# A change to a kernel

A Trainium2 kernel in raw Bass for eight cores. Each change is traced through the code before it is run; then its result is given, and at the end why.

## The inputs

From the reference program:

~~~python
D_MODEL = 1024
BATCH = 8
SEQ = 4096
DEPTH = 1
MEM_LEN = 256
N_MLSTM_HEADS = 4
MLSTM_HEAD_DIM = 128
MLSTM_WIDTH = N_MLSTM_HEADS * MLSTM_HEAD_DIM
CONV_WIDTH = 4
MLSTM_CHUNK = 128
N_DIFF_HEADS = 4
DIFF_QK_DIM = 64
DIFF_V_DIM = 2 * DIFF_QK_DIM
DIFF_WIDTH = N_DIFF_HEADS * DIFF_V_DIM
Q_BLOCK = 128
N_MEM_HEADS = 4
MEM_HEAD_DIM = 128
MEM_WIDTH = N_MEM_HEADS * MEM_HEAD_DIM
MIX_WIDTH = MLSTM_WIDTH + DIFF_WIDTH + MEM_WIDTH
IN_WIDTHS = (MLSTM_WIDTH, MLSTM_WIDTH, MLSTM_WIDTH,
             2 * N_DIFF_HEADS * DIFF_QK_DIM, 2 * N_DIFF_HEADS * DIFF_QK_DIM, DIFF_WIDTH, DIFF_WIDTH,
             MEM_WIDTH, MEM_WIDTH)
IN_WIDTH = 4608
NORM_EPS = 1e-6
def setup_inputs(seed: int = 0) -> dict:
    key = jax.random.key(seed)
    ks = jax.random.split(key, 24)
    nrm = jax.random.normal
    f32 = jnp.float32
    H = N_MLSTM_HEADS
    b_i = 0.1 * nrm(ks[10], (DEPTH, H), f32)
    b_f = 3.0 + 3.0 * jax.random.uniform(ks[11], (DEPTH, H), f32)
    return {
        'x': nrm(ks[0], (BATCH, SEQ, D_MODEL), f32),
        'mem': nrm(ks[1], (BATCH, MEM_LEN, D_MODEL), f32),
        'norm_g': 1.0 + 0.02 * nrm(ks[2], (DEPTH, D_MODEL), f32),
        'w_in': nrm(ks[3], (DEPTH, D_MODEL, IN_WIDTH), f32) * D_MODEL ** -0.5,
        'conv_w': nrm(ks[4], (DEPTH, CONV_WIDTH, MLSTM_WIDTH), f32) * CONV_WIDTH ** -0.5,
        'conv_b': 0.01 * nrm(ks[5], (DEPTH, MLSTM_WIDTH), f32),
        'wq_m': nrm(ks[6], (DEPTH, H, MLSTM_HEAD_DIM, MLSTM_HEAD_DIM), f32) * MLSTM_HEAD_DIM ** -0.5,
        'wk_m': nrm(ks[7], (DEPTH, H, MLSTM_HEAD_DIM, MLSTM_HEAD_DIM), f32) * MLSTM_HEAD_DIM ** -0.5,
        'wv_m': nrm(ks[8], (DEPTH, H, MLSTM_HEAD_DIM, MLSTM_HEAD_DIM), f32) * MLSTM_HEAD_DIM ** -0.5,
        'w_if': nrm(ks[9], (DEPTH, 3 * MLSTM_WIDTH, 2 * H), f32) * (3 * MLSTM_WIDTH) ** -0.5,
        'b_if': jnp.concatenate([b_i, b_f], axis=-1),
        'mnorm_g': 1.0 + 0.02 * nrm(ks[12], (DEPTH, MLSTM_WIDTH), f32),
        'skip_m': 1.0 + 0.02 * nrm(ks[13], (DEPTH, MLSTM_WIDTH), f32),
        'lam_q1': 0.1 * nrm(ks[14], (DEPTH, DIFF_QK_DIM), f32),
        'lam_k1': 0.1 * nrm(ks[15], (DEPTH, DIFF_QK_DIM), f32),
        'lam_q2': 0.1 * nrm(ks[16], (DEPTH, DIFF_QK_DIM), f32),
        'lam_k2': 0.1 * nrm(ks[17], (DEPTH, DIFF_QK_DIM), f32),
        'dnorm_g': 1.0 + 0.02 * nrm(ks[18], (DEPTH, DIFF_WIDTH), f32),
        'mem_norm_g': 1.0 + 0.02 * nrm(ks[19], (DEPTH, D_MODEL), f32),
        'w_mem_kv': nrm(ks[20], (DEPTH, D_MODEL, 2 * MEM_WIDTH), f32) * D_MODEL ** -0.5,
        'w_out': nrm(ks[21], (DEPTH, MIX_WIDTH, D_MODEL), f32) * MIX_WIDTH ** -0.5,
        'final_g': 1.0 + 0.02 * nrm(ks[22], (D_MODEL,), f32),
    }
~~~

## The kernel

This version passes the check below. Parts that the changes do not touch are left out, as marked.

~~~python
import math
from contextlib import ExitStack
import numpy as np
import concourse.bass as bass
import concourse.mybir as mybir
from concourse.bass_utils import run_bass_kernel_spmd
F32 = mybir.dt.float32
BF16 = mybir.dt.bfloat16
AF = mybir.ActivationFunctionType
ALU = mybir.AluOpType
S_LEN = 4096
D = 1024
NT = 32
NB = 8
NH = 4
EPS = 1e-6
LN_SQRT_DH = 0.5 * math.log(128.0)
G_X, G_MEM, CONVW, CONVB, MG, SK, DG, BI, BFC = 0, 8, 16, 32, 36, 40, 44, 48, 49
def build_nc():
    nc = bass.Bass("TRN2", target_bir_lowering=False)
    def din(name, shape):
        return nc.dram_tensor(name, shape, F32, kind="ExternalInput").ap()
    x_d = din("x", [S_LEN, D])
    mem_d = din("mem", [256, D])
# ... lines 25 to 27 left out
    wq_d = din("wq", [4, 128, 128])
    wk_d = din("wk", [4, 128, 128])
    wv_d = din("wv", [4, 128, 128])
    wif_d = din("w_if", [1536, 8])
    cst_d = din("cst", [128, 512])
    par_d = din("par", [128, 320])
    fg_d = din("fg", [128, D])
    out_d = nc.dram_tensor("out", [S_LEN, D], F32, kind="ExternalOutput").ap()
    win_v = win_d.rearrange("(c p) f -> p c f", p=128)
    wkv_v = wkv_d.rearrange("(c p) f -> p c f", p=128)
    wout_v = wout_d.rearrange("(c p) f -> p c f", p=128)
    with ExitStack() as top:
        def sbuf(es, name, shape, dt):
            return es.enter_context(nc.sbuf_tensor(name, shape, dt))
        def sem(name):
            return top.enter_context(nc.semaphore(name))
        psw = top.enter_context(nc.psum_tensor("psw", [128, 4096], F32))
        ps = [psw[:, 512 * i:512 * (i + 1)] for i in range(8)]
        cstt = sbuf(top, "cstt", [128, 512], F32)
# ... lines 47 to 53 stand in the diff
        xmy = sbuf(top, "xmy", [128, 4, S_LEN + 4], BF16)
# ... lines 55 to 63 stand in the diff
        ycT = sbuf(top, "ycT", [128, 4, S_LEN], BF16)
# ... lines 65 to 182 stand in the diff
    m_w, m_halo, m_init = sem("m_w"), sem("m_halo"), sem("m_init")
# ... lines 184 to 197 stand in the diff
        if c < NT - 4:
            order += [(n, c + 4) for n in ("q", "kf")]
        if c < NT - 2:
            order += [(n, c + 2) for n in ("z", "o", "k", "v")]
        if c >= 1:
            order += [("y", c - 1)]
    order += [("y", NT - 1)]
    use = {kind: u for u, kind in enumerate(order)}
    def bank(kind):
        return ps[use[kind] % NR]
    def freed(kind):
        return m_free[use[kind] % NR]
    def nth(kind):
        return use[kind] // NR + 1
    with ExitStack() as es, nc.Block() as block:
        wqkv = sbuf(es, "wqkv", [128, 3, 4, 128], BF16)
        wif_bf = sbuf(es, "wif_bf", [128, 12, 8], BF16)
        mg = sbuf(es, "mg", [128, 2, 4, 8], BF16)
        xcv = sbuf(es, "xcv", [128, 4, S_LEN], BF16)
        gsc = sbuf(es, "gsc", [128, 1536], F32)
        tgb = [gsc[:, 512 * i:512 * (i + 1)].rearrange("p (h d) -> p h d", d=128) for i in range(3)]
        rows = gsc[:, 0:896].rearrange("p (i t) -> p i t", t=128)
        gsp = gsc[:, 896:1152].rearrange("p (i t) -> p i t", t=128)
        Gtok = gsc[:, 1152:1408].rearrange("p (c g) -> p c g", g=8)
        GIr, GFr, LF, Fp, U_, W2_, TH_ = [rows[:, i, :] for i in range(7)]
        colsb = sbuf(es, "colsb", [128, 8], F32)
        rowt = sbuf(es, "rowt", [1, 4, 128], F32)
        Ebc = sbuf(es, "Ebc", [128, 128], F32)
        Wt = sbuf(es, "Wt", [128, 2, 128], F32)
        qTb = [wm_bf[:, 4 * i:4 * i + 4, 0:512] for i in range(2)]
        kTb = [sbuf(es, "kT%d" % i, [128, 4, 512], BF16) for i in range(2)]
# ... lines 229 to 242 stand in the diff
        UPv = psw[:, 3072:4096].rearrange("p (h x) -> p h x", x=256)[:, :, 0:129]
        def col(i):
            return colsb[:, i:i + 1]
        def xcol(t0, n):
            return slice(CX + t0, CX + t0 + n)
        def tok(c):
            return slice(c * 128, (c + 1) * 128)
        def tin(c):
            return slice((c % 4) * 128, (c % 4 + 1) * 128)
        def den_of(c):
            return smb[c % 2][:, 0:4]
        def e2_of(c):
            return smb[c % 2][:, 4:8]
        def mv_of(c):
            return smb[c % 2][:, 48:56].rearrange("p (h t) -> p h t", t=2)
        def rstd_of(c):
# ... lines 259 to 273 stand in the diff
                                   in1=part[:, SK:SK + 4].unsqueeze(2).to_broadcast([128, 4, 128]), op=ALU.mult).then_inc(l_xs, 1)
            def weight_column(c):
                pool.wait_ge(g_v, 16)
                if c >= 3:
                    pool.wait_ge(l_ab, c - 2)
                pool.tensor_copy(out=V2b[c % 3][:, :, 128], in_=Wt[:, 0, 4 * c:4 * c + 4]).then_inc(l_wc, 1)
            def scale(c):
                pool.wait_ge(l_ag, 4 * c + 4)
# ... lines 282 to 284 left out
                pool.tensor_tensor(out=rstd_of(c), in0=mv_of(c)[:, :, 1], in1=e2_of(c), op=ALU.add).then_inc(l_rstd, 1)
                pool.wait_ge(l_rstd, 2 * c + 1)
                pool.tensor_tensor(out=rstd_of(c), in0=rstd_of(c), in1=mhalf[:], op=ALU.pow).then_inc(l_rstd, 1)
            def gate_out(c):
                z = ("z", 4 * (c // 4) + 3)
                pool.wait_ge(freed(z), nth(z))
                pool.wait_ge(freed(("y", c)), nth(("y", c)))
                pool.tensor_tensor(out=xmy[:, :, xcol(c * 128, 128)], in0=hsb[c % 3][:],
                                   in1=zsb[(c // 4) % 2][:, :, tin(c)], op=ALU.mult).then_inc(l_y, 1)
# ... lines 294 to 305 left out
        def _(pe):
            def take(kind):
                if nth(kind) > 1:
                    pe.wait_ge(freed(kind), nth(kind) - 1)
                return bank(kind)
            def ready(kind):
                pe.wait_ge(freed(kind), nth(kind))
            def project(kind, lhs, rhs):
# ... lines 314 to 316 left out
                m.then_inc(m_rot, 1)
            def front_block(b, h):
# ... lines 319 to 321 left out
                pe.matmul(o[:], lhsT=wqkv[:, 0, h, :], rhs=xcv[:, h, cols], start=True, stop=True,
                          skip_group_check=True).then_inc(m_rot, 1)
                o = take(("kf", 4 * b + h))
                pe.matmul(o[:], lhsT=wqkv[:, 1, h, :], rhs=xcv[:, h, cols], start=True, stop=True,
                          skip_group_check=True).then_inc(m_rot, 1)
            def front_chunk(c):
# ... lines 328 to 331 left out
                for n, j in (("k", 1), ("v", 2)):
                    o = take((n, c))
                    for h in range(4):
                        src = xcv[:, h, tok(c)] if j == 1 else xmy[:, h, xcol(c * 128, 128)]
                        m = pe.matmul(o[:, h * 128:(h + 1) * 128], lhsT=src, rhs=wqkv[:, j, h, :], start=True, stop=True,
                                      skip_group_check=True)
                    m.then_inc(m_rot, 1)
# ... lines 339 to 360 left out
            def attend(c):
# ... lines 362 to 366 left out
                else:
                    pe.wait_ge(m_init, 1)
                for h in range(4):
                    oc = slice((h % 2) * 256, (h % 2) * 256 + 129)
                    pe.matmul(AB[h // 2][:, oc], lhsT=sqkb[c % 2][:, h, :], rhs=V2b[c % 3][:, h, :], start=h % 2 == 0,
                              stop=False, skip_group_check=True)
                    m = pe.matmul(AB[h // 2][:, oc], lhsT=qTb[(c // 4) % 2][:, h, tin(c)], rhs=Cnbb[c % 2][:, h, :],
                                  start=False, stop=True, skip_group_check=True)
                m.then_inc(l_ab, 1)
            def back(c):
                o = take(("y", c))
                pe.wait_ge(l_ln, 4 * c + 4)
# ... lines 379 to 406 stand in the diff
                    t0 = b * 512 + tt * 128
                    for h in range(4):
                        pe.matmul(ps[3][:, tt * 8:(tt + 1) * 8], lhsT=xcv[:, h, t0:t0 + 128], rhs=mg[:, 0, h, :],
                                  start=h == 0, stop=False, skip_group_check=True)
# ... lines 411 to 420 stand in the diff
            pe.wait_ge(g_v, 1)
            pe.transpose(out=ps[4][:, 0:128], in_=gsp[:, 0, :], identity=ident)
# ... lines 423 to 428 stand in the diff
            pe.wait_ge(g_v, 8)
            pe.matmul(ps[4][0:1, 384:512], lhsT=rows[:, 4, 127:128], rhs=ident, start=True, stop=True,
                      skip_group_check=True).then_inc(g_p, 1)
            pe.wait_ge(g_v, 13)
            pe.matmul(ps[4][:, 257:258], lhsT=rowt[:, 1, :], rhs=ones_f[0:1, 0:1], start=True, stop=True,
                      skip_group_check=True).then_inc(g_p, 1)
            pe.matmul(ps[5][:, 0:128], lhsT=ones_f[0:1, :], rhs=rowt[:, 3, :], start=True, stop=True,
                      skip_group_check=True).then_inc(g_p, 1)
            pe.wait_ge(g_a, 5)
            for i in range(2):
                t = pe.transpose(out=ps[6][:, 128 * i:128 * (i + 1)], in_=rows[:, 5 + i, :], identity=ident)
# ... lines 440 to 453 left out
                    back(c - 1)
            back(NT - 1)
        @block.scalar
        def _(act):
            def evac(kind, out, func=AF.Copy, scale=1.0):
                act.wait_ge(m_rot, use[kind] + 1)
                act.activation(out=out, in_=bank(kind)[:], func=func, scale=scale).then_inc(freed(kind), 1)
            def silu_conv(b, h):
# ... lines 462 to 471 stand in the diff
                    act.copy(out=xmy[:, h, xcol(b * 512, 512)], in_=bank(("xm", n))[:])
                    if n >= 2:
                        act.wait_ge(m_xcv, n - 1)
                    act.activation(out=caccb[n % 2][:], in_=bank(("xm", n))[:], func=AF.Identity,
                                   scale=part[:, CONVW + 4 * h + 3:CONVW + 4 * h + 4],
                                   bias=part[:, CONVB + h:CONVB + h + 1]).then_inc(freed(("xm", n)), 1)
            silu_conv(NB - 1, 2)
            silu_conv(NB - 1, 3)
            def front_block(b, h):
# ... lines 481 to 484 left out
                evac(("q", 4 * b + h), qTb[p][:, h, :])
# ... lines 486 to 496 left out
            act.wait_ge(m_xcv, 4 * NB)
# ... lines 498 to 500 left out
            act.activation(out=LF, in_=GFr, func=AF.Exp, bias=col(0), scale=-1.0).then_inc(g_a, 1)
            act.wait_ge(g_a, 1)
            act.activation(out=LF, in_=LF, func=AF.Ln, bias=1.0).then_inc(g_a, 1)
# ... lines 504 to 506 left out
            act.activation(out=W2_, in_=GIr, func=AF.Exp, bias=col(3)).then_inc(g_a, 1)
            act.activation(out=TH_, in_=Fp, func=AF.Exp, bias=col(4)).then_inc(g_a, 1)
            def carry(c):
# ... lines 510 to 512 left out
                act.copy(out=Cnbb[c % 2][:], in_=Cn[:]).then_inc(l_cnb, 1)
            def norm(c):
                act.wait_ge(l_nmr, c + 1)
                for h in range(4):
                    act.activation(out=hsb[c % 3][:, h, :], in_=hsb[c % 3][:, h, :], func=AF.Identity,
                                   scale=smb[c % 2][:, 56 + h:57 + h], bias=smb[c % 2][:, 60 + h:61 + h]).then_inc(l_ln, 1)
# ... lines 519 to 521 left out
                if c + 1 < NT:
                    carry(c + 1)
                if c < NT - 4:
                    front_block(c // 4 + 1, c % 4)
                if c < NT - 2:
                    front_chunk(c + 2)
                if c >= 1:
                    norm(c - 1)
# ... lines 530 to 549 stand in the diff
                        if j >= 1:
                            dve.wait_ge(m_conv, 3 * n + j)
                        dve.scalar_tensor_tensor(out=ca[:], in0=xmy[:, h, xcol(b * 512 + j - 3, 512)],
                                                 scalar=part[:, CONVW + 4 * h + j:CONVW + 4 * h + j + 1], in1=ca[:],
                                                 op0=ALU.mult, op1=ALU.add).then_inc(m_conv, 1)
                if b >= 1:
                    gate_rows(b - 1)
            gate_rows(NB - 1)
            dve.wait_ge(m_gtok, NB)
# ... lines 559 to 561 left out
            dve.tensor_copy(out=rows[:, 0:2, :], in_=ps[4][:, 0:256].rearrange("p (a t) -> p a t", t=128)).then_inc(g_v, 1)
            dve.tensor_scalar(out=col(0), in0=part[:, BFC:BFC + 1], scalar1=-1.0, scalar2=None, op0=ALU.mult).then_inc(g_v, 1)
            dve.wait_ge(g_a, 2)
            dve.tensor_tensor_scan(out=Fp, data0=LF, data1=LF, initial=0.0, op0=ALU.add, op1=ALU.bypass).then_inc(g_v, 1)
            dve.wait_ge(g_p, 2)
            dve.tensor_copy(out=col(1), in_=ps[4][:, 256:257]).then_inc(g_v, 1)
            dve.wait_ge(g_v, 5)
            dve.tensor_scalar(out=Fp, in0=Fp, scalar1=col(1), scalar2=None, op0=ALU.add).then_inc(g_v, 1)
            dve.wait_ge(g_v, 6)
            dve.scalar_tensor_tensor(out=GIr, in0=GIr, scalar=part[:, BI:BI + 1], in1=Fp, op0=ALU.add, op1=ALU.add).then_inc(g_v, 1)
# ... lines 572 to 588 left out
            dve.tensor_scalar(out=col(3), in0=ps[4][:, 257:258], scalar1=-1.0, scalar2=-LN_SQRT_DH, op0=ALU.mult,
                              op1=ALU.add).then_inc(g_v, 1)
            dve.tensor_scalar(out=col(4), in0=ps[4][:, 257:258], scalar1=-1.0, scalar2=None, op0=ALU.mult).then_inc(g_v, 1)
# ... lines 592 to 594 left out
            dve.wait_ge(m_init, 1)
            def values(c):
                kind = ("v", c)
                dve.wait_ge(m_rot, use[kind] + 1)
                if c >= 3:
                    dve.wait_ge(l_ab, c - 2)
                dve.tensor_tensor(out=V2b[c % 3][:, :, 0:128], in0=bank(kind)[:].rearrange("p (h d) -> p h d", d=128),
                                  in1=Wt[:, 0, 4 * c:4 * c + 4].unsqueeze(2).to_broadcast([128, 4, 128]),
                                  op=ALU.mult).then_inc(freed(kind), 1)
            def mask(c):
# ... lines 605 to 607 left out
                dve.tensor_tensor(out=sqkb[c % 2][:], in0=ps[3][:].rearrange("p (h d) -> p h d", d=128),
                                  in1=triu.unsqueeze(1).to_broadcast([128, 4, 128]), op=ALU.mult).then_inc(l_mask, 1)
            def state(c):
# ... lines 611 to 615 left out
                dve.tensor_tensor(out=Cn[:], in0=Cn[:], in1=upv, op=ALU.add).then_inc(l_cadd, 1)
# ... lines 617 to 625 left out
            def outputs(c):
# ... lines 627 to 629 left out
                dve.wait_ge(freed(("o", c)), nth(("o", c)))
# ... lines 631 to 649 left out
            def back(c):
                kind = ("y", c)
                dve.wait_ge(m_rot, use[kind] + 1)
# ... lines 653 to 657 left out
                s.then_inc(freed(kind), 1)
# ... lines 659 to 675 left out
def diff_stage(nc, sbuf, sem, ps, psw, win_v, part, mask_bf, ident_bf, hT, ydT):
# ... lines 677 to 681 left out
    d_c, d_od, d_ss, d_pow, d_on, d_y = (sem("d_" + n) for n in ("c", "od", "ss", "pow", "on", "y"))
# ... lines 683 to 702 left out
    def bank(kind, i):
        return where[kind, i][1]
# ... lines 705 to 709 left out
    with ExitStack() as es, nc.Block() as block:
# ... lines 711 to 721 left out
        junk = j64[:].bitcast(BF16)
        smb = [sbuf(es, "dsm%d" % i, [128, 20], F32) for i in range(2)]
        mhalf = sbuf(es, "dmhalf", [128, 4], F32)
# ... lines 725 to 734 left out
        def ss(n):
            return smb[n % 2][:, 12:16]
# ... lines 737 to 739 left out
        def _(pool):
            def load(h):
                if h >= 2:
                    pool.wait_ge(d_rot, done("job", 32 * (h - 1) - 1))
                for j, off in enumerate((2048, 1536, 2560, 3072)):
                    pool.dma_start(out=wdb[h % 2][:, j, :, :],
                                   in_=win_v[:, :, off + h * 128:off + (h + 1) * 128]).then_inc(d_w[h % 2][j], 16)
            load(0)
            load(1)
            pool.memset(mhalf[:], -0.5)
            pool.memset(V1b[0][:, :, 128], 1.0)
            pool.memset(V1b[1][:, :, 128], 1.0).then_inc(d_init, 1)
            for n in range(32):
                pool.wait_ge(d_ss, 5 * n + 5)
                pool.tensor_tensor(out=rstd(n), in0=rstd(n), in1=mhalf[:], op=ALU.pow).then_inc(d_pow, 1)
                if n in (6, 14):
                    load(2 + n // 8)
        @block.tensor
        def _(pe):
            def take(kind, i):
                if nth(kind, i) > 1:
                    pe.wait_ge(d_rfree[bank(kind, i)], nth(kind, i) - 1)
                return ps[bank(kind, i)]
            def ready(kind, i):
                pe.wait_ge(d_rfree[bank(kind, i)], nth(kind, i))
# ... lines 765 to 832 left out
        def _(act):
            act.wait_ge(d_lam, 2)
            act.activation(out=lamt[:, 2:4], in_=lamt[:, 0:2], func=AF.Exp).then_inc(d_lam_a, 1)
            def gate(i):
                if JOBS[i][2] == 3:
                    act.wait_ge(d_rot, done("job", i))
                    if i >= 4:
                        act.wait_ge(d_rfree[bank("job", i - 4)], nth("job", i - 4))
                    act.activation(out=tz[:], in_=ps[bank("job", i)][:], func=AF.Tanh, scale=0.5).then_inc(d_z, 1)
            for i in range(NPRO):
                gate(i)
            for s in range(NS):
                f = cut(s)
                act.wait_ge(d_qk, s + 1)
                if s >= NP:
                    act.wait_ge(d_pv, s - NP + 1)
                act.activation(out=ptb[s % NP][:, :, f:512], in_=pair(s)[:, :, f:512], func=AF.Exp).then_inc(d_exp, 1)
                if s in JOB_AT:
                    gate(JOB_AT[s])
        @block.vector
        def _(dve):
# ... lines 854 to 960 left out
def cross_stage(nc, sbuf, sem, ps, psw, win_v, ident_bf, hT, kmT, vm1, ycT):
# ... lines 962 to 966 left out
    with ExitStack() as es, nc.Block() as block:
# ... lines 968 to 984 left out
        def _(pool):
            for h in range(NH):
                if h >= 2:
                    pool.wait_ge(c_pz, NB * (h - 1))
                for j, off in ((0, 3584), (1, 4096)):
                    pool.dma_start(out=wcb[h % 2][:, j, :, :],
                                   in_=win_v[:, :, off + h * 128:off + (h + 1) * 128]).then_inc(c_w[h % 2][j], 16)
        @block.tensor
        def _(pe):
            def project(n, j, o):
# ... lines 995 to 997 left out
                for c in range(8):
                    m = pe.matmul(o[:], lhsT=wcb[h % 2][:, j, c, :], rhs=hT[:, c, cols(n)], start=c == 0, stop=c == 7,
                                  skip_group_check=True)
# ... lines 1001 to 1017 left out
            def turn(n):
# ... lines 1019 to 1022 left out
                for t in range(4):
                    for k in range(2):
                        m = pe.transpose(out=o[:, k, t * 128:(t + 1) * 128], in_=pb[n % 2][:, t, k * 128:(k + 1) * 128],
                                         identity=ident_bf[:])
                m.then_inc(c_t, 1)
            def values(n):
# ... lines 1029 to 1031 left out
                for k in range(2):
                    m = pe.matmul(ps[7][:], lhsT=vm1[:, k, n // NB, :], rhs=pTb[n % 2][:, k, :], start=k == 0, stop=k == 1,
                                  skip_group_check=True)
# ... lines 1035 to 1047 left out
        def _(act):
            def exps(n):
                act.wait_ge(c_mx, n + 1)
                if n >= 2:
                    act.wait_ge(c_t, n - 1)
                for t in range(4):
                    act.activation(out=pb[n % 2][:, t, :], in_=sc(n)[:, t, :], func=AF.Exp, bias=nmax(n)[:, t:t + 1],
                                   accum_out=rowsum(n)[:, t:t + 1]).then_inc(c_exp, 1)
            def turned(n):
                act.wait_ge(c_t, n + 1)
                if n >= 2:
                    act.wait_ge(c_pv, n - 1)
                act.copy(out=pTb[n % 2][:].rearrange("p k q -> p (k q)"), in_=ps[6][:].bitcast(BF16)).then_inc(c_te, 1)
            def gate(n):
                act.wait_ge(c_pz, n + 1)
                if n >= 1:
                    act.wait_ge(c_ze, n)
                act.activation(out=thb[:], in_=ps[1][:], func=AF.Tanh, scale=0.5).then_inc(c_th, 1)
            for i in range(NU + 2):
                if i >= 2:
                    turned(i - 2)
                if 1 <= i <= NU:
                    exps(i - 1)
                if i < NU:
                    gate(i)
# ... lines 1073 to 1112 left out
def out_stage(nc, sbuf, sem, ps, wout_v, fg_d, x_d, out_d, hT, ymT, ydT, ycT):
    NXB, PF = 6, 4
# ... lines 1115 to 1123 left out
        xtb = [hf32[:, i * D:(i + 1) * D] for i in range(NXB)]
        fgt = hf32[:, NXB * D:(NXB + 1) * D]
        junk = sbuf(es, "junk4", [128, D], BF16)
# ... lines 1127 to 1129 left out
        def _(pool):
            for c in range(12):
                pool.dma_start(out=wout_bf[:, c, :], in_=wout_v[:, c, :]).then_inc(o_w, 16)
            pool.wait_ge(o_w, 192)
        @block.sync
        def _(sp):
            def load(i):
                if i >= NXB:
                    sp.wait_ge(o_st[i % NXB], 16 * (i // NXB))
                sp.dma_start(out=xtb[i % NXB], in_=x_d[i * 128:(i + 1) * 128, :]).then_inc(o_x[i % NXB], 16)
            sp.dma_start(out=fgt, in_=fg_d[:, :]).then_inc(o_fg, 16)
            for i in range(PF):
                load(i)
            for i in range(NT):
                if i + PF < NT:
                    load(i + PF)
                sp.wait_ge(o_fin, i + 1)
                sp.dma_start(out=out_d[i * 128:(i + 1) * 128, :], in_=xtb[i % NXB]).then_inc(o_st[i % NXB], 16)
            for i in range(NT - NXB, NT):
                sp.wait_ge(o_st[i % NXB], 16 * (i // NXB + 1))
        @block.tensor
        def _(pe):
            pe.wait_ge(o_w, 192)
            for i in range(NT):
                tcs = slice(i * 128, (i + 1) * 128)
                for half in range(2):
                    if i >= 4:
                        pe.wait_ge(o_add, 2 * (i - 4) + half + 1)
                    for ch, (src, h) in enumerate(ysrc):
                        m = pe.matmul(ps[2 * (i % 4) + half][:], lhsT=src[:, h, tcs], rhs=wout_bf[:, ch, half * 512:(half + 1) * 512],
                                      start=ch == 0, stop=ch == 11, skip_group_check=True)
                    m.then_inc(o_mm, 1)
        @block.scalar
        def _(act):
            for i in range(NT):
                p = i % NXB
                act.wait_ge(o_add, 2 * i + 2)
                if i >= 1:
                    act.wait_ge(o_sq, i)
                act.activation(out=junk[:], in_=xtb[p], func=AF.Square, accum_out=ss4[:, 2 * p:2 * p + 1]).then_inc(o_sq, 1)
                act.wait_ge(o_sq, i + 1)
                act.activation(out=ss4[:, 2 * p + 1:2 * p + 2], in_=ss4[:, 2 * p:2 * p + 1], func=AF.Sqrt, bias=EPS,
                               scale=1.0 / D).then_inc(o_sqrt, 1)
        @block.vector
        def _(dve):
            dve.wait_ge(o_fg, 16)
            for i in range(NT):
                p = i % NXB
                rs = ss4[:, 2 * p + 1:2 * p + 2]
                dve.wait_ge(o_x[p], 16 * (i // NXB + 1))
                for half in range(2):
                    hc = slice(half * 512, (half + 1) * 512)
                    dve.wait_ge(o_mm, 2 * i + half + 1)
                    dve.tensor_tensor(out=xtb[p][:, hc], in0=ps[2 * (i % 4) + half][:], in1=xtb[p][:, hc],
                                      op=ALU.add).then_inc(o_add, 1)
                dve.wait_ge(o_sqrt, i + 1)
                dve.reciprocal(out=rs, in_=rs).then_inc(o_rs, 1)
                dve.wait_ge(o_rs, i + 1)
                dve.scalar_tensor_tensor(out=xtb[p], in0=xtb[p], scalar=rs, in1=fgt, op0=ALU.mult,
                                         op1=ALU.mult).then_inc(o_fin, 1)
# ... lines 1190 to 1236 left out
~~~

## The check

Each version is built for the chip and then run in the instruction-level simulator with its race detector on. The run must end, and the outputs must be finite and agree with the reference within bounds. A version can fail by a data race, a semaphore race, a deadlock, NaN or inf, wrong values, a read of memory that it has not written, or a refusal by the build. The simulator fills memory that was never written with NaN and refuses most reads of bytes that still belong to an earlier tile. The race detector takes semaphore waits and drains, with what follows from them, as order. Queue order serves between TensorE's matmuls and transposes, except in the row-tile case below; on another engine it does not order a compute instruction's write after an earlier compute instruction's read, whatever the distance. It also counts as data races, when nothing orders them, two engines on one PSUM bank and 32-partition quadrant, reads included; two matmuls from different row tiles of one tiling mode into one bank and quadrant; and two Pool instructions in which different Q7 cores both read or both write the same 16 partitions, the cores being counted from each operand's start partition. A wait on an engine's compute instruction covers its earlier compute instructions. Most reads of SBUF or PSUM bytes last written under another tensor's name are refused, padding included.

## Change 1, to the kernel above

~~~diff
--- before.py
+++ after.py
@@ -47,7 +47,6 @@
         ident, triu, m1c, ones_f = (cstt[:, 128 * i:128 * (i + 1)] for i in range(4))
         part = sbuf(top, "part", [128, 320], F32)
         mask_bf = sbuf(top, "mask_bf", [128, 128], BF16)
-        ones_bf = sbuf(top, "ones_bf", [128, 128], BF16)
         ident_bf = sbuf(top, "ident_bf", [128, 128], BF16)
         kmT = sbuf(top, "kmT", [128, 4, 256], BF16)
         vm1 = sbuf(top, "vm1", [128, 2, 4, 128], BF16)
@@ -55,9 +54,8 @@
         hT = sbuf(top, "hT", [128, 8, S_LEN], BF16)
         wm_cm = nc.sbuf_tensor("wm_bf", [128, 8, 1536], BF16)
         wm_bf = wm_cm.__enter__()
-        norm_stage(nc, top, sbuf, sem, ps, cst_d, par_d, wkv_v, win_v, mem_d, x_d, cstt, part,
-                   mask_bf, ones_bf, ident_bf, kmT, vm1, hT, wm_bf)
-        mlstm_stage(nc, sbuf, sem, ps, psw, (wq_d, wk_d, wv_d), wif_d, cstt, part, ident_bf, xmy, hT, wm_bf)
+        mlstm_stage(nc, sbuf, sem, ps, psw, (cst_d, par_d), (wkv_v, win_v, (wq_d, wk_d, wv_d), wif_d), (mem_d, x_d),
+                    cstt, part, (mask_bf, ident_bf), (kmT, vm1), xmy, hT, wm_bf)
         wm_cm.__exit__(None, None, None)
         ydT = sbuf(top, "ydT", [128, 4, S_LEN], BF16)
         diff_stage(nc, sbuf, sem, ps, psw, win_v, part, mask_bf, ident_bf, hT, ydT)
@@ -65,118 +63,17 @@
         cross_stage(nc, sbuf, sem, ps, psw, win_v, ident_bf, hT, kmT, vm1, ycT)
         out_stage(nc, sbuf, sem, ps, wout_v, fg_d, x_d, out_d, hT, xmy[:, :, 4:4 + S_LEN], ydT, ycT)
     return nc
-def norm_stage(nc, top, sbuf, sem, ps, cst_d, par_d, wkv_v, win_v, mem_d, x_d, cstt, part,
-               mask_bf, ones_bf, ident_bf, kmT, vm1, hT, wm_bf):
+def mlstm_stage(nc, sbuf, sem, ps, psw, consts_d, weights_d, rows_d, cstt, part, small_bf, mem_kv, xmy, hT, wm_bf):
+    cst_d, par_d = consts_d
+    wkv_v, win_v, wqkv_d, wif_d = weights_d
+    mem_d, x_d = rows_d
+    mask_bf, ident_bf = small_bf
+    kmT, vm1 = mem_kv
     NTILE = 2 + NT
-    n_cst, n_wkv, n_wm = sem("n_cst"), sem("n_wkv"), sem("n_wm")
+    n_cst, n_const = sem("n_cst"), sem("n_const")
     n_x = [sem("n_x%d" % i) for i in range(4)]
-    n_sq, n_sqrt, n_rs, n_xn = sem("n_sq"), sem("n_sqrt"), sem("n_rs"), sem("n_xn")
-    n_tr, n_ev, n_const = sem("n_tr"), sem("n_ev"), sem("n_const")
-    n_km, n_vm, n_kmev = sem("n_km"), sem("n_vm"), sem("n_kmev")
-    with ExitStack() as es, nc.Block() as block:
-        xtb = [sbuf(es, "xt%d" % i, [128, D], F32) for i in range(4)]
-        xnb = [sbuf(es, "xn%d" % i, [128, D], BF16) for i in range(3)]
-        junk = sbuf(es, "junk", [128, D], BF16)
-        ssb = sbuf(es, "ssb", [128, 8], F32)
-        memT = sbuf(es, "memT", [128, 8, 256], BF16)
-        wkv_bf = sbuf(es, "wkv_bf", [128, 8, 1024], BF16)
-        def rows(k):
-            return mem_d[k * 128:(k + 1) * 128, :] if k < 2 else x_d[(k - 2) * 128:(k - 1) * 128, :]
-        @block.sync
-        def _(sp):
-            sp.dma_start(out=cstt[:], in_=cst_d[:, :]).then_inc(n_cst, 16)
-            sp.dma_start(out=part[:], in_=par_d[:, :]).then_inc(n_cst, 16)
-            for k in range(NTILE):
-                if k >= 4:
-                    sp.wait_ge(n_xn, k - 3)
-                sp.dma_start(out=xtb[k % 4][:], in_=rows(k)).then_inc(n_x[k % 4], 16)
-        @block.gpsimd
-        def _(pool):
-            for c in range(8):
-                pool.dma_start(out=wkv_bf[:, c, :], in_=wkv_v[:, c, :]).then_inc(n_wkv, 16)
-            for c in range(8):
-                pool.dma_start(out=wm_bf[:, c, :], in_=win_v[:, c, 0:1536]).then_inc(n_wm, 16)
-            pool.wait_ge(n_wm, 128)
-        @block.scalar
-        def _(act):
-            def stats(k):
-                ss = ssb[:, 2 * (k % 4):2 * (k % 4) + 1]
-                rs = ssb[:, 2 * (k % 4) + 1:2 * (k % 4) + 2]
-                act.wait_ge(n_x[k % 4], 16 * (k // 4 + 1))
-                if k >= 1:
-                    act.wait_ge(n_sq, k)
-                act.activation(out=junk[:], in_=xtb[k % 4][:], func=AF.Square, accum_out=ss).then_inc(n_sq, 1)
-                act.wait_ge(n_sq, k + 1)
-                act.activation(out=rs, in_=ss, func=AF.Sqrt, bias=EPS, scale=1.0 / D).then_inc(n_sqrt, 1)
-            stats(0)
-            for k in range(NTILE):
-                if k + 1 < NTILE:
-                    stats(k + 1)
-                act.wait_ge(n_rs, k + 1)
-                if k >= 3:
-                    act.wait_ge(n_tr, 2 * (k - 3) + 2)
-                act.activation(out=xnb[k % 3][:], in_=xtb[k % 4][:], func=AF.Copy,
-                               scale=ssb[:, 2 * (k % 4) + 1:2 * (k % 4) + 2]).then_inc(n_xn, 1)
-            for h in range(4):
-                act.wait_ge(n_km, h + 1)
-                act.activation(out=kmT[:, h, :], in_=ps[4 + h % 2][:, 0:256], func=AF.Identity,
-                               scale=128.0 ** -0.5).then_inc(n_kmev, 1)
-        @block.vector
-        def _(dve):
-            def inv(k):
-                rs = ssb[:, 2 * (k % 4) + 1:2 * (k % 4) + 2]
-                dve.wait_ge(n_sqrt, k + 1)
-                dve.reciprocal(out=rs, in_=rs).then_inc(n_rs, 1)
-            dve.wait_ge(n_cst, 32)
-            dve.tensor_copy(out=mask_bf[:], in_=cstt[:, 128:256])
-            dve.tensor_copy(out=ones_bf[:], in_=cstt[:, 384:512])
-            dve.tensor_copy(out=ident_bf[:], in_=cstt[:, 0:128]).then_inc(n_const, 1)
-            inv(0)
-            for k in range(NTILE):
-                if k + 1 < NTILE:
-                    inv(k + 1)
-                g0, dst, col = (G_MEM, memT, k * 128) if k < 2 else (G_X, hT, (k - 2) * 128)
-                for half in range(2):
-                    dve.wait_ge(n_tr, 2 * k + half + 1)
-                    dve.tensor_tensor(
-                        out=dst[:, 4 * half:4 * half + 4, col:col + 128],
-                        in0=ps[2 * (k % 4) + half][:].bitcast(BF16)[:, 0:512].rearrange("p (j t) -> p j t", t=128),
-                        in1=part[:, g0 + 4 * half:g0 + 4 * half + 4].unsqueeze(2).to_broadcast([128, 4, 128]),
-                        op=ALU.mult).then_inc(n_ev, 1)
-            for mt in range(2):
-                dve.wait_ge(n_vm, mt + 1)
-                dve.tensor_copy(out=vm1[:, mt, :, :], in_=ps[6 + mt][:].rearrange("p (h d) -> p h d", d=128))
-        @block.tensor
-        def _(pe):
-            pe.wait_ge(n_const, 1)
-            for k in range(NTILE):
-                pe.wait_ge(n_xn, k + 1)
-                for half in range(2):
-                    if k >= 4:
-                        pe.wait_ge(n_ev, 2 * (k - 4) + half + 1)
-                    psb = ps[2 * (k % 4) + half][:].bitcast(BF16)
-                    for j in range(4):
-                        c = 4 * half + j
-                        t = pe.transpose(out=psb[:, j * 128:(j + 1) * 128], in_=xnb[k % 3][:, c * 128:(c + 1) * 128],
-                                         identity=ident_bf[:])
-                    t.then_inc(n_tr, 1)
-            pe.wait_ge(n_wkv, 128)
-            for h in range(4):
-                if h < 2:
-                    pe.wait_ge(n_ev, 2 * 30 + h + 1)
-                else:
-                    pe.wait_ge(n_kmev, h - 1)
-                for c in range(8):
-                    m = pe.matmul(ps[4 + h % 2][:, 0:256], lhsT=wkv_bf[:, c, h * 128:(h + 1) * 128], rhs=memT[:, c, :],
-                                  start=c == 0, stop=c == 7, skip_group_check=True)
-                m.then_inc(n_km, 1)
-            for mt in range(2):
-                pe.wait_ge(n_ev, 2 * 31 + mt + 1)
-                for c in range(8):
-                    m = pe.matmul(ps[6 + mt][:], lhsT=memT[:, c, mt * 128:(mt + 1) * 128], rhs=wkv_bf[:, c, 512:1024],
-                                  start=c == 0, stop=c == 7, skip_group_check=True)
-                m.then_inc(n_vm, 1)
-def mlstm_stage(nc, sbuf, sem, ps, psw, wqkv_d, wif_d, cstt, part, ident_bf, xmy, hT, wm_bf):
+    n_sq, n_ms, n_rs, n_xn, n_tr, n_ev = sem("n_sq"), sem("n_ms"), sem("n_rs"), sem("n_xn"), sem("n_tr"), sem("n_ev")
+    n_wx, n_wkv, n_wo = sem("n_wx"), sem("n_wkv"), sem("n_wo")
     ident, triu, m1c, ones_f = (cstt[:, 128 * i:128 * (i + 1)] for i in range(4))
     NR = 3
     CX = 4
@@ -184,14 +81,20 @@
     m_rot = sem("m_rot")
     m_free = [sem("m_free%d" % i) for i in range(NR)]
     m_conv, m_xcv = sem("m_conv"), sem("m_xcv")
-    m_wt, m_wtc, m_mg, m_mgc = sem("m_wt"), sem("m_wtc"), sem("m_mg"), sem("m_mgc")
+    m_kv = sem("m_kv")
     m_gate, m_gtok = sem("m_gate"), sem("m_gtok")
     g_v, g_a, g_p = sem("g_v"), sem("g_a"), sem("g_p")
     l_s, l_mask, l_ab, l_up = sem("l_s"), sem("l_mask"), sem("l_ab"), sem("l_up")
     l_cadd, l_ct, l_cnb, l_wc = sem("l_cadd"), sem("l_ct"), sem("l_cnb"), sem("l_wc")
     l_hs, l_st, l_ag, l_den, l_rstd, l_nmr = (sem("l_" + n) for n in ("hs", "st", "ag", "den", "rstd", "nmr"))
     l_ln, l_xs, l_y = sem("l_ln"), sem("l_xs"), sem("l_y")
-    order = [("xm", 4 * b + h) for b in range(NB) for h in range(4)]
+    order = []
+    for b in range(NB):
+        order += [("xm", 4 * b + h) for h in range(4)]
+        if b == 0:
+            order += [("wt", 0), ("wt", 1), ("mg", 0)]
+        if b == 1:
+            order += [("km", 0), ("km", 1), ("vm", 0), ("vm", 1)]
     order += [(n, h) for h in range(4) for n in ("q", "kf")]
     order += [(n, c) for c in range(2) for n in ("z", "o", "k", "v")]
     for c in range(NT):
@@ -229,14 +132,28 @@
         zsb = [sbuf(es, "zs%d" % i, [128, 4, 512], BF16) for i in range(2)]
         wT = kTb[0][:].rearrange("p h t -> p (h t)")[:, 0:1536].rearrange("p (i e) -> p i e", e=128)
         caccb = [zsb[0][:].rearrange("p h t -> p (h t)").bitcast(F32)[:, 512 * i:512 * (i + 1)] for i in range(2)]
-        ktb = [sbuf(es, "kt%d" % i, [128, 4, 128], BF16) for i in range(2)]
-        V2b = [sbuf(es, "V2_%d" % i, [128, 4, 129], BF16) for i in range(3)]
-        sqkb = [sbuf(es, "sqk%d" % i, [128, 4, 128], BF16) for i in range(2)]
+        scr = sbuf(es, "scr", [128, 4, 512], BF16)
+        ktb = [scr[:, i, :].rearrange("p (h d) -> p h d", d=128) for i in range(2)]
+        sqkb = [scr[:, 2 + i, :].rearrange("p (h d) -> p h d", d=128) for i in range(2)]
+        vc = sbuf(es, "vc", [128, 5 * 516], BF16)
+        vcv = [vc[:, 516 * i:516 * (i + 1)].rearrange("p (h d) -> p h d", d=129) for i in range(5)]
+        V2b, Cnbb = vcv[0:3], [vcv[4], vcv[3]]
         Cn = sbuf(es, "Cn", [128, 4, 129], F32)
-        Cnbb = [sbuf(es, "Cnb%d" % i, [128, 4, 129], BF16) for i in range(2)]
         hsb = [sbuf(es, "hs%d" % i, [128, 4, 128], F32) for i in range(3)]
         smb = [sbuf(es, "sm%d" % i, [128, 64], F32) for i in range(2)]
         mhalf = sbuf(es, "mhalf", [128, 4], F32)
+        ssb = sbuf(es, "ssb", [128, 8], F32)
+        xtb = [t[:].rearrange("p h t -> p (h t)").bitcast(F32) for t in (kTb[1], zsb[1], scr)] + [vc[:, 0:2048].bitcast(F32)]
+        xnb = [t[:].rearrange("p h d -> p (h d)").bitcast(BF16) for t in hsb]
+        memT = xmy[:, 0, CX + 2048:CX + 4096].rearrange("p (c t) -> p c t", t=256)
+        def wkv(c, f0, f1):
+            return xcv[:, c // 2, 2048 + (c % 2) * 1024 + f0:2048 + (c % 2) * 1024 + f1]
+        def row_tile(k):
+            return mem_d[k * 128:(k + 1) * 128, :] if k < 2 else x_d[(k - 2) * 128:(k - 1) * 128, :]
+        def ss(k):
+            return ssb[:, 2 * (k % 4):2 * (k % 4) + 1]
+        def rs(k):
+            return ssb[:, 2 * (k % 4) + 1:2 * (k % 4) + 2]
         AB = [ps[4], ps[5]]
         UP = [ps[6], ps[7]]
         ABv = psw[:, 2048:3072].rearrange("p (h x) -> p h x", x=256)[:, :, 0:129]
@@ -259,15 +176,42 @@
             return smb[c % 2][:, 56:60]
         def nmr_of(c):
             return smb[c % 2][:, 60:64]
+        @block.sync
+        def _(sp):
+            sp.dma_start(out=cstt[:], in_=cst_d[:, :]).then_inc(n_cst, 16)
+            sp.dma_start(out=part[:], in_=par_d[:, :]).then_inc(n_cst, 16)
+            for k in range(NTILE):
+                if k >= 4:
+                    sp.wait_ge(n_xn, k - 3)
+                sp.dma_start(out=xtb[k % 4], in_=row_tile(k)).then_inc(n_x[k % 4], 16)
         @block.gpsimd
         def _(pool):
-            for j in range(3):
-                pool.dma_start(out=wqkv[:, j, :, :], in_=wqkv_d[j].rearrange("h d e -> d h e")).then_inc(m_w, 16)
-            pool.dma_start(out=wif_bf[:], in_=wif_d.rearrange("(j p) g -> p j g", p=128)).then_inc(m_w, 16)
+            pool.memset(mhalf[:], -0.5)
             pool.memset(xmy[:, :, 0:CX], 0.0).then_inc(m_halo, 1)
-            pool.memset(mhalf[:], -0.5)
             pool.memset(Cn[:], 0.0)
             pool.memset(Cnbb[0][:], 0.0).then_inc(m_init, 1)
+            def load_weights(k):
+                if k < 4:
+                    for c in (2 * k, 2 * k + 1):
+                        pool.dma_start(out=wm_bf[:, c, 0:512], in_=win_v[:, c, 0:512]).then_inc(n_wx, 16)
+                elif k < 7:
+                    j = k - 4
+                    pool.dma_start(out=wqkv[:, j, :, :], in_=wqkv_d[j].rearrange("h d e -> d h e")).then_inc(m_w, 16)
+                    if j == 2:
+                        pool.dma_start(out=wif_bf[:], in_=wif_d.rearrange("(j p) g -> p j g", p=128)).then_inc(m_w, 16)
+                elif k < 11:
+                    for c in (2 * (k - 7), 2 * (k - 7) + 1):
+                        pool.dma_start(out=wkv(c, 0, 1024), in_=wkv_v[:, c, :]).then_inc(n_wkv, 16)
+                elif 16 <= k < 24:
+                    c = k - 16
+                    pool.dma_start(out=wm_bf[:, c, 512:1536], in_=win_v[:, c, 512:1536]).then_inc(n_wo, 16)
+            for k in range(NTILE):
+                load_weights(k)
+                pool.wait_ge(n_ms, k + 1)
+                pool.tensor_tensor(out=rs(k), in0=rs(k), in1=mhalf[:, 0:1], op=ALU.pow).then_inc(n_rs, 1)
+                pool.wait_ge(n_rs, k + 1)
+                pool.tensor_scalar(out=xnb[k % 3], in0=xtb[k % 4], scalar1=rs(k), scalar2=1.0, op0=ALU.mult,
+                                   op1=ALU.mult).then_inc(n_xn, 1)
             def skip_x(c):
                 pool.wait_ge(m_rot, use[("k", c)] + 1)
                 pool.tensor_tensor(out=xcv[:, :, tok(c)], in0=xcv[:, :, tok(c)],
@@ -379,28 +323,57 @@
                 for h in range(4):
                     t = pe.transpose(out=o[:, h * 128:(h + 1) * 128], in_=hsb[c % 3][:, h, :], identity=ident)
                 t.then_inc(m_rot, 1)
-            pe.wait_ge(m_w, 64)
-            for i in range(12):
-                b = ps[3 + i // 8][:].bitcast(BF16)
-                t = pe.transpose(out=b[:, (i % 8) * 128:(i % 8 + 1) * 128], in_=wqkv[:, i // 4, i % 4, :], identity=ident_bf[:])
-            t.then_inc(m_wt, 1)
-            pe.wait_ge(m_wtc, 2)
-            for h in range(4):
-                pe.matmul(ps[5][:, h * 8:(h + 1) * 8], lhsT=wT[:, h, :], rhs=wif_bf[:, h, :], start=True, stop=False,
-                          skip_group_check=True)
-                pe.matmul(ps[5][:, h * 8:(h + 1) * 8], lhsT=wT[:, 4 + h, :], rhs=wif_bf[:, 4 + h, :], start=False, stop=True,
-                          skip_group_check=True)
-            for h in range(4):
-                m = pe.matmul(ps[6][:, h * 8:(h + 1) * 8], lhsT=wT[:, 8 + h, :], rhs=wif_bf[:, 8 + h, :], start=True, stop=True,
+            def turn_rows(k):
+                pe.wait_ge(n_xn, k + 1)
+                if k >= 4:
+                    pe.wait_ge(n_ev, k - 3)
+                o = ps[4 + k % 4][:].bitcast(BF16)
+                for c in range(8):
+                    t = pe.transpose(out=o[:, c * 128:(c + 1) * 128], in_=xnb[k % 3][:, c * 128:(c + 1) * 128],
+                                     identity=ident_bf[:])
+                t.then_inc(n_tr, 1)
+            def gate_weights():
+                pe.wait_ge(m_w, 64)
+                for u in range(2):
+                    o = take(("wt", u))[:].bitcast(BF16)
+                    for i in range(8 * u, 8 + 4 * u):
+                        t = pe.transpose(out=o[:, (i % 8) * 128:(i % 8 + 1) * 128], in_=wqkv[:, i // 4, i % 4, :],
+                                         identity=ident_bf[:])
+                    t.then_inc(m_rot, 1)
+                o = take(("mg", 0))
+                ready(("wt", 0))
+                ready(("wt", 1))
+                for h in range(4):
+                    pe.matmul(o[:, h * 8:(h + 1) * 8], lhsT=wT[:, h, :], rhs=wif_bf[:, h, :], start=True, stop=False,
                               skip_group_check=True)
-            m.then_inc(m_mg, 1)
+                    pe.matmul(o[:, h * 8:(h + 1) * 8], lhsT=wT[:, 4 + h, :], rhs=wif_bf[:, 4 + h, :], start=False, stop=True,
+                              skip_group_check=True)
+                for h in range(4):
+                    m = pe.matmul(o[:, 32 + h * 8:32 + (h + 1) * 8], lhsT=wT[:, 8 + h, :], rhs=wif_bf[:, 8 + h, :], start=True,
+                                  stop=True, skip_group_check=True)
+                m.then_inc(m_rot, 1)
+            def memory_kv():
+                pe.wait_ge(n_wkv, 128)
+                for u in range(2):
+                    o = take(("km", u))
+                    for h in (2 * u, 2 * u + 1):
+                        for c in range(8):
+                            m = pe.matmul(o[:, (h % 2) * 256:(h % 2 + 1) * 256], lhsT=wkv(c, h * 128, (h + 1) * 128),
+                                          rhs=memT[:, c, :], start=c == 0, stop=c == 7, skip_group_check=True)
+                    m.then_inc(m_rot, 1)
+                for mt in range(2):
+                    o = take(("vm", mt))
+                    for c in range(8):
+                        m = pe.matmul(o[:], lhsT=memT[:, c, mt * 128:(mt + 1) * 128], rhs=wkv(c, 512, 1024), start=c == 0,
+                                      stop=c == 7, skip_group_check=True)
+                    m.then_inc(m_rot, 1)
             def gates(b):
                 ready(("xm", 4 * b + 3))
                 ready(("xm", 4 * b + 2))
                 ready(("xm", 4 * b + 1))
                 pe.wait_ge(m_xcv, 4 * b + 4)
                 if b == 0:
-                    pe.wait_ge(m_mgc, 2)
+                    ready(("mg", 0))
                 else:
                     pe.wait_ge(m_gtok, b)
                 for tt in range(4):
@@ -411,10 +384,21 @@
                         m = pe.matmul(ps[3][:, tt * 8:(tt + 1) * 8], lhsT=xmy[:, h, xcol(t0, 128)], rhs=mg[:, 1, h, :],
                                       start=False, stop=h == 3, skip_group_check=True)
                 m.then_inc(m_gate, 1)
+            pe.wait_ge(n_const, 1)
+            for k in range(6):
+                turn_rows(k)
+            pe.wait_ge(n_wx, 128)
             for b in range(NB):
+                pe.wait_ge(n_ev, 6 + 4 * b)
                 for h in range(4):
+                    if 4 * b + h + 6 < NTILE:
+                        turn_rows(4 * b + h + 6)
                     project(("xm", 4 * b + h), lambda c: wm_bf[:, c, h * 128:(h + 1) * 128],
                             lambda c: hT[:, c, b * 512:(b + 1) * 512])
+                if b == 0:
+                    gate_weights()
+                if b == 1:
+                    memory_kv()
                 if b >= 1:
                     gates(b - 1)
             gates(NB - 1)
@@ -423,6 +407,7 @@
             pe.transpose(out=ps[4][:, 128:256], in_=gsp[:, 1, :], identity=ident).then_inc(g_p, 1)
             for h in range(4):
                 front_block(0, h)
+            pe.wait_ge(n_wo, 128)
             pe.wait_ge(g_v, 4)
             pe.matmul(ps[4][:, 256:257], lhsT=m1c, rhs=rows[:, 3, 127:128], start=True, stop=True,
                       skip_group_check=True).then_inc(g_p, 1)
@@ -462,10 +447,23 @@
                 n = 4 * b + h
                 act.wait_ge(m_conv, 3 * n + 3)
                 act.activation(out=xcv[:, h, b * 512:(b + 1) * 512], in_=caccb[n % 2][:], func=AF.Silu).then_inc(m_xcv, 1)
+            def square(k):
+                act.wait_ge(n_x[k % 4], 16 * (k // 4 + 1))
+                if k >= 3:
+                    act.wait_ge(n_tr, k - 2)
+                act.activation(out=xnb[k % 3], in_=xtb[k % 4], func=AF.Square, scale=1.0 / 32,
+                               accum_out=ss(k)).then_inc(n_sq, 1)
+            for k in range(7):
+                square(k)
             act.wait_ge(m_halo, 1)
             for b in range(NB):
+                if b == 2:
+                    for u in range(2):
+                        evac(("km", u), kmT[:, 2 * u:2 * u + 2, :].rearrange("p h t -> p (h t)"), AF.Copy, 128.0 ** -0.5)
                 for h in range(4):
                     n = 4 * b + h
+                    if n + 7 < NTILE:
+                        square(n + 7)
                     if n >= 2:
                         silu_conv((n - 2) // 4, (n - 2) % 4)
                     act.wait_ge(m_rot, use[("xm", n)] + 1)
@@ -530,20 +528,51 @@
             norm(NT - 1)
         @block.vector
         def _(dve):
-            dve.wait_ge(m_wt, 1)
-            dve.tensor_copy(out=wT[:, 0:8, :], in_=ps[3][:].bitcast(BF16).rearrange("p (i e) -> p i e", e=128)).then_inc(m_wtc, 1)
-            dve.tensor_copy(out=wT[:, 8:12, :],
-                            in_=ps[4][:].bitcast(BF16)[:, 0:512].rearrange("p (i e) -> p i e", e=128)).then_inc(m_wtc, 1)
-            dve.wait_ge(m_mg, 1)
-            dve.tensor_copy(out=mg[:, 0, :, :], in_=ps[5][:, 0:32].rearrange("p (h g) -> p h g", g=8)).then_inc(m_mgc, 1)
-            dve.tensor_copy(out=mg[:, 1, :, :], in_=ps[6][:, 0:32].rearrange("p (h g) -> p h g", g=8)).then_inc(m_mgc, 1)
+            dve.wait_ge(n_cst, 32)
+            dve.tensor_copy(out=mask_bf[:], in_=cstt[:, 128:256])
+            dve.tensor_copy(out=ident_bf[:], in_=cstt[:, 0:128]).then_inc(n_const, 1)
+            def mean_square(k):
+                dve.wait_ge(n_sq, k + 1)
+                if k >= 4:
+                    dve.wait_ge(n_xn, k - 3)
+                dve.tensor_scalar(out=rs(k), in0=ss(k), scalar1=EPS, scalar2=None, op0=ALU.add).then_inc(n_ms, 1)
+            def turned(k):
+                dve.wait_ge(n_tr, k + 1)
+                dst, t0, g0 = (memT, k * 128, G_MEM) if k < 2 else (hT, (k - 2) * 128, G_X)
+                dve.tensor_tensor(out=dst[:, :, t0:t0 + 128],
+                                  in0=ps[4 + k % 4][:].bitcast(BF16).rearrange("p (c t) -> p c t", t=128),
+                                  in1=part[:, g0:g0 + 8].unsqueeze(2).to_broadcast([128, 8, 128]), op=ALU.mult).then_inc(n_ev, 1)
+            def gate_weights():
+                for u in range(2):
+                    kind = ("wt", u)
+                    dve.wait_ge(m_rot, use[kind] + 1)
+                    dve.tensor_copy(out=wT[:, 8 * u:8 + 4 * u, :], in_=bank(kind)[:].bitcast(BF16)[:, 0:1024 - 512 * u]
+                                    .rearrange("p (i e) -> p i e", e=128)).then_inc(freed(kind), 1)
+                kind = ("mg", 0)
+                dve.wait_ge(m_rot, use[kind] + 1)
+                dve.tensor_copy(out=mg[:].rearrange("p a h g -> p (a h g)"), in_=bank(kind)[:, 0:64]).then_inc(freed(kind), 1)
+            def memory_values():
+                for mt in range(2):
+                    kind = ("vm", mt)
+                    dve.wait_ge(m_rot, use[kind] + 1)
+                    dve.tensor_copy(out=vm1[:, mt, :, :].rearrange("p h d -> p (h d)"), in_=bank(kind)[:]).then_inc(freed(kind), 1)
             def gate_rows(b):
                 dve.wait_ge(m_gate, b + 1)
                 dve.tensor_copy(out=Gtok[:, b * 4:(b + 1) * 4, :],
                                 in_=ps[3][:, 0:32].rearrange("p (t g) -> p t g", g=8)).then_inc(m_gtok, 1)
+            for k in range(6):
+                mean_square(k)
+                turned(k)
             for b in range(NB):
+                if b == 1:
+                    gate_weights()
+                if b == 2:
+                    memory_values()
                 for h in range(4):
                     n = 4 * b + h
+                    if n + 6 < NTILE:
+                        mean_square(n + 6)
+                        turned(n + 6)
                     ca = caccb[n % 2]
                     dve.wait_ge(freed(("xm", n)), nth(("xm", n)))
                     for j in range(3):
~~~

### Trace

1. Hunks in order.
 - `ones_bf` is removed, the separate norm stage is merged into `mlstm_stage`, and its Block boundary goes.
 - New semaphores are `n_cst`, `n_const`, `n_x[4]`, `n_sq`, `n_ms`, `n_rs`, `n_xn`, `n_tr`, `n_ev`, `n_wx`, `n_wkv`, `n_wo`. `m_wt`, `m_wtc`, `m_mg`, `m_mgc` go, and `m_kv` has no printed use.
 - `order` gains `wt`, `mg`, `km`, `vm`.
 - `scr` carries ktb/sqkb and `vc` carries V2b/Cnbb. `xtb`, `xnb`, `memT`, `wkv` become views.
 - SP loads rows. Pool loads weights and normalises. PE gains `turn_rows`, `gate_weights`, `memory_kv`. ACT gains `square` and the km evacuation. DVE gains `mean_square`, `turned` and the evacuations.

2. Space and view sizes. ktb plus sqkb were 4 × 1024 B, and `scr` is 4096 B. V2b plus Cnbb were 5 × 1032 B, and `vc` is 5160 B. `ssb` adds 32 B and `ones_bf` releases 256 B, so mLSTM space does not grow. kTb[1], zsb[1], scr and `vc[:, 0:2048]` each give 1024 F32; each hsb gives 1024 BF16. `memT` is 2048 elements, 8 × 256. `wkv` ends at column 2048+1024+1024 = 4096. All fit, and each is read under its own tensor's name.

3. Does `memset(Cnbb[0])` collide with row tiles in `vc`? `Cnbb[0]` is `vcv[4]`, elements 2064 to 2579, while xtb[3] ends at 2047. Disjoint. Cnbb[1] and V2b do overlap xtb[3], but are written only after the gate phase, which follows all 34 tiles on DVE.

4. Row ring. SP at k=4 waits `n_xn` 1; at k=33, `n_xn` 30, so tile 29 has left xtb[1]. ACT's read precedes that through `n_sq`, `n_ms`, `n_xn`. `square(3)` reuses xnb[0] after `n_tr` 1, so PE has read tile 0; `square(33)` waits `n_tr` 31, tile 30. Pool overwrites the Square output only after `n_ms`, which follows `n_sq`. The old Square result in the slot is ordered before the new one by the same chain.

5. Small columns. `rs(4)` rewrites rs(0) after `n_xn` 1. Could `ss(4)` be overwritten before DVE reads ss(0)? The row DMA for tile 4 waits `n_xn` 1, behind `n_ms` 1, and ACT waits for that DMA. Pool's power result is read after `n_rs` k+1. Values: Square with scale 1/32 sums x²/1024; EPS is added, then power -0.5: the old formula.

6. Pool reads `mhalf[:, 0:1]` at k=0. Does any wait cover `pool.memset(mhalf[:], -0.5)`? `n_ms` 1 derives from ACT, SP and DVE, none of which has yet waited on `m_halo`. So only Pool's queue stands between them. The Trainium skill's GPSIMD page warns about a Pool instruction reading partitions that a different Q7 core wrote; each core runs its share of consecutive instructions in turn. Both operands start at partition 0 with 128 partitions, so the same core writes and reads, with three memsets and weight DMA starts between. The check explicitly refuses queue order for a write after a read; this is a read after a write. It stays the least certain spot.

7. PSUM for `turn_rows`: bank 4+k%4, with `n_ev` k-3 at k=4 guarding tile 0. Rotation uses banks 0 to 2 and gates bank 3. At k=33 the bank is 5; DVE evacuates it before any `g_v`, and PE waits `g_v` 1 before reusing bank 4. No bank conflict appears.

8. Rotation numbers. xm0..3 are uses 0..3; wt0=4 (bank 1), wt1=5 (bank 2), mg=6 (bank 0); xm4..7 = 7..10; km0=11, km1=12, vm0=13, vm1=14; xm8=15. PE issues in that order and increments `m_rot` once each; each use is freed once. `take(vm1)` needs km0 freed, which ACT does at b=2 after xm7, without waiting for PE beyond km0.

9. Deadlock, first trips. ACT squares 0..6; square(6) needs `n_tr` 4, which needs only tiles 0..3. DVE alternates `mean_square(k)` and `turned(k)`; PE turns k from `n_xn`. PE at n=0 turns tile 6, whose square ACT did in the prologue. `n_wx` loads are issued in Pool's k=0..3, before that wait.

10. Middle trips. ACT at n needs `n_tr` n+5, tile n+4, turned by PE before project n-2. PE at n needs tile n+6, whose square ACT did at n-1 and whose `mean_square` DVE does at n, after conv n-1. Conv n-1 needs xm n-1 freed by ACT at n-1, whose silu is n-3. No cycle. After b=0 PE waits for wt0/wt1, which DVE frees after conv 3; that needs xm3, already projected. At the end of b=1 DVE waits for gates(0), which follow `memory_kv`; that needs only ACT for vm1. `memory_values` comes afterwards, and xm9 is the first to need vm0 freed.

11. Last trips. `n_ev` at b is 6+4b: DVE has turned tile 4b+5 at n=4b-1. At b=7, 34 = NTILE. n=27 turns tile 33; ACT n=26 squares tile 33. Counts meet exactly.

12. Scratch in xmy and xcv. `memT` sits in head 0, tokens 2048 up; ACT first writes there at xm16, after `m_rot` has passed the vm uses. `wkv` lies in xcv tokens 2048 up; silu of block 4 follows xm16 likewise. Conv of block 3 reads at most token 2046. Gates and convs of early blocks read no scratch.

13. Weights. `m_w` totals 64; `n_wx`, `n_wkv`, `n_wo` each 128; every wait takes the full total. The z/o weights at 512:1536 do not overlap qTb at 0:512. PE waits `n_wo` before the chunk front work in the order printed; the lines calling `front_chunk` are left out. qTb is written only after `m_rot` shows all xm products done.

14. Removed waits. `m_wtc` is replaced by `ready(("wt", u))`, `m_mgc` by `ready(("mg", 0))`. The old Block end ordered `part`: ACT now reaches it through `n_const` and `m_rot`, after DVE's `n_cst` 32. `mg` packing: columns 0:32 and 32:64 match `a h g`. Each group in that bank closes before the next start, so the cleared bits lose no open sum.

15. Operands. Pool touches only SBUF; DVE reads one PSUM tensor; ACT's Copy evacuation is 512 wide both sides. All legal.

16. Weighing: no wait cycle, overlap or value change is found. The riskiest new access is the `mhalf` read of step 6, supported by per-core Pool order rather than a semaphore. Among the overlays the riskiest is xnb reuse, closed by `act.wait_ge(n_tr, k - 2)`. The forecast is a pass, with the remaining doubt a data race at `mhalf`.

Verdict before the run: it passes the check (chance of passing: 73 in 100).

### Result

The version failed with a data race.

~~~text
RaceCondition: Single-core race (core 0)
READ(mhalf) without proper synchronization with prior op WRITE(mhalf) which is Pool instruction #5, but this READ is only synchronized with Pool instructions through #4.
Prior Instruction I-114 :  PL Memset out=[dt.float32@mhalf_set:[[4, 128], [1, 4]]] mode=Const constant=3204448256 
Current Instruction I-121 :  PL TensorTensor out=[dt.float32@ssb_set+1:[[8, 128], [1, 1]]] in=[dt.float32@ssb_set+1:[[8, 128], [1, 1]], dt.float32@mhalf_set:[[4, 128], [1, 1]]] op=AluOpType.pow  update:S[n_rs]++1
~~~

## Trying a fix

Steps 6 and 16 already marked this spot, though step 6 let queue order pass. The read in I-121, the first power, is ordered only through Pool #4; the write of mhalf, I-114, is #5. The repair can supply a Pool wait on a memset's completion, or an explicit drain.

~~~diff
--- before.py
+++ after.py
@@ -191,4 +191,5 @@
             pool.memset(Cn[:], 0.0)
             pool.memset(Cnbb[0][:], 0.0).then_inc(m_init, 1)
+            pool.wait_ge(m_init, 1)
             def load_weights(k):
                 if k < 4:
~~~

A wait on m_init covers Pool's earlier instructions, so mhalf is ordered before every power, the later ones in scale included. The four memsets before the wait depend on no other engine, and no count changes, so no deadlock can arise. Pool's later reads of ssb and its writes to xnb already rest on n_ms and n_rs. The remaining risk is a second race in the overlays or left-out lines that this first stop hid. Chance of passing: 82 in 100.

The patched version passed the check.

The run confirms that the wait closes the race, and the check reported no second fault; the patched version was not run on a chip. It cures the fault by a completion wait. Placed before `load_weights(0)`, it gives up the overlap of the first weight loads with the memsets. The same line just before `pool.wait_ge(n_ms, k + 1)` would keep those loads ahead of the wait, but this was not run.

## Why change 1 failed

By the check's wording, waits, drains and what follows from them are order, and queue order serves compute instructions only between TensorE's matmuls and transposes, except in the row-tile case. Two Pool compute instructions on the same bytes, of which at least one writes them, therefore need a wait or a drain between them, or order that follows from one.

In the passing kernel `pool.wait_ge(l_rstd, 2 * c + 1)`, on a Pool add issued after the memset, covered the read of `mhalf` by the pow that follows it.

Harm on a chip is not settled. Both operands start at partition 0, so each Q7 core reads what it wrote, while the Trainium skill's GPSIMD page warns about different cores. Three memsets and a DMA-dependent wait stand between, so harm is unlikely.

The trace in hindsight. Step 6 found the exact access and that "only Pool's queue stands between them", then closed it with "this is a read after a write". It read the check's sentence on writes after earlier reads as a licence for other pairs. It also used the same-core argument as an ordering rule; in the check, cores count only in the separate rule on Pool pairs that both read or both write the same 16 partitions.

The printed code showed the gap: `.then_inc(m_init, 1)` had no Pool wait before the loop, while the old pow came after a wait on `l_rstd`. Step 14, listing removed waits, never considered this added read.

Step 1 lists as new several semaphores that the old norm stage already had under the same names; only `n_ms`, `n_wx`, `n_wo` and `m_kv` are new names. The 34 tiles and uses 11 to 15 recount correctly.

To carry over. When a change adds an earlier read of a constant that the same Pool engine sets by memset, follow the waits before its first read back to a semaphore that this memset or a later Pool compute instruction increments, or find a drain between the two. The same holds for any bytes that one Pool compute instruction writes and a later one reads. Pool program order and matching cores do not satisfy this race detector.
